# A change to a kernel

A Trainium2 kernel in raw Bass. Each change is traced through the code before it is run; then its result is given, and at the end why.

## The inputs

From the reference program:

~~~python
D_MODEL = 1024
BATCH = 1
SEQ = 512
DEPTH = 1
HEAD_DIM = 64
NSA_HEADS = 8
NSA_KV_HEADS = 2
NSA_REP = NSA_HEADS // NSA_KV_HEADS
CMP_LEN = 32
CMP_STRIDE = 16
CMP_HIDDEN = 256
SLC_LEN = 64
SLC_COUNT = 16
WINDOW = 512
DSA_HEADS = 8
KV_LATENT = 128
IDX_HEADS = 8
IDX_DIM = 64
IDX_TOPK_MAX = 256
N_HEADS_TOTAL = NSA_HEADS + DSA_HEADS
MIX_WIDTH = N_HEADS_TOTAL * HEAD_DIM
N_BUCKETS = 32
BUCKET_EXACT = 16
BUCKET_MAX_DIST = 128
N_EXPERTS = 32
TOP_K = 4
D_EXPERT = D_MODEL
SWIGLU_LIMIT = 7.0
SWIGLU_ALPHA = 1.702
MOE_BLOCK = 128
Q_BLOCK = 128
SLC_Q_BLOCK = 32
FORCE_SCORE = 1e4
LN_EPS = 1e-5
RMS_EPS = 1e-6
DEEPNORM_ALPHA = (2 * DEPTH) ** 0.25
DEEPNORM_BETA = (8 * DEPTH) ** -0.25
IN_COLS = sum(IN_SPLITS)
kernel_name = 'hybrid_nsa_dsa_moe_deepnorm_block'
~~~

The reference program's inputs, by name, type and shape:

~~~text
x: float32 [1, 512, 1024]
c: float32 [1, 1024]
w_ada: float32 [1, 1024, 6144]
b_ada: float32 [1, 6144]
w_in: float32 [1, 1024, 2528]
cmp_k_pos: float32 [1, 32, 64]
cmp_k_w1: float32 [1, 2048, 256]
cmp_k_w2: float32 [1, 256, 64]
cmp_v_pos: float32 [1, 32, 64]
cmp_v_w1: float32 [1, 2048, 256]
cmp_v_w2: float32 [1, 256, 64]
ckv_gain: float32 [1, 128]
kidx_gain: float32 [1, 64]
kidx_bias: float32 [1, 64]
w_uk: float32 [1, 8, 128, 64]
w_uv: float32 [1, 8, 128, 64]
nsa_out_gain: float32 [1, 512]
dsa_out_gain: float32 [1, 512]
rel_bias: float32 [32, 16]
w_out: float32 [1, 1024, 1024]
ln1_gain: float32 [1, 1024]
ln1_bias: float32 [1, 1024]
w_router: float32 [1, 1024, 32]
b_router: float32 [1, 32]
w_gate: float32 [1, 32, 1024, 1024]
b_gate: float32 [1, 32, 1024]
w_up: float32 [1, 32, 1024, 1024]
b_up: float32 [1, 32, 1024]
w_down: float32 [1, 32, 1024, 1024]
b_down: float32 [1, 32, 1024]
ln2_gain: float32 [1, 1024]
ln2_bias: float32 [1, 1024]
~~~

## The kernel

This version passes the check below. Parts that the changes do not touch are left out, as marked.

~~~python
import math
from contextlib import ExitStack
import concourse.bass as bass
import numpy as np
from concourse import mybir
T = 512
D = 1024
P = 128
QT = T // P
KC = D // P
DH = 64
NH = 8
NG = 2
CMP_LEN, CMP_STRIDE = 32, 16
NCMP = (T - CMP_LEN) // CMP_STRIDE + 1
LC = CMP_LEN * DH // P
FH = 256
TOPK_KEYS = min(256, T // 4)
NE = 32
TOPK_EXP = 4
BIG = 1e30
ALPHA = 2 ** 0.25
N_BUCKETS = 32
EW = 1024
MW = 896
IN_COLS = 2528
W_IN_MOVES = [(896, 2048, 128), (1152, 2176, 152), (1816, 2328, 128), (2456, 2456, 72), (1944, 1536, 512)]
# ... lines 28 to 30 left out
QN, KCC, VCC, KSC, KWC, QD, QI, NAT = 0, 512, 640, 768, 896, 1024, 1536, 2048
NATW = 480
N_VS, N_VW, N_GATE, N_CKV, N_KI, N_WI = 0, 128, 256, 280, 408, 472
SLC, WIN, DSA = 0, 1, 2
STEPS = [(b, p, q) for p in range(4) for q in range(QT) for b in (SLC, WIN)]
STEPS += [(DSA, p, q) for p in range(4, NH) for q in range(QT)]
NS = len(STEPS)
CP = 32
NKK = 56
GT = 32
NX = 128
NXL = NX + 4
NOWHERE = 4096
C_ID, C_TRI, C_IOTA, C_CMASK, C_CAUS, C_TV, C_W = 0, 128, 256, 384, 512, 640, 644
M_J, M_IOTA, M_TIE, M_THR, M_K, M_PAR, M_E, M_W = 0, 1, 33, 66, 82, 210, 338, 339
FIRST_A, FIRST_B = 0, 1
RATE, LEAD, AFTER = 0.72, -0.5, 0.5
CHOSEN_FIRST, CHOSEN = 4, 20
STEP, NONE_LEFT, OUT, LEFT = 256.0, 128.0, -6000.0, 8192.0
def build_layer(nc, a, out):
    f32, bf16, i32, u32 = mybir.dt.float32, mybir.dt.bfloat16, mybir.dt.int32, mybir.dt.uint32
    ALU, ACT, AX = mybir.AluOpType, mybir.ActivationFunctionType, mybir.AxisListType
    ds = bass.ds
    ctx = ExitStack()
    with ctx:
        def sb(name, shape, dt=f32):
            return ctx.enter_context(nc.sbuf_tensor(name, shape, dt))
        def sem(name):
            return ctx.enter_context(nc.semaphore(name))
# ... lines 60 to 68 left out
        def part(first, *shape):
            n = 1
            for s in shape:
                n *= s
            v = att[:, first:first + n]
            if len(shape) == 2:
                v = v.rearrange("p (a b) -> p a b", a=shape[0])
            return v
# ... lines 77 to 92 left out
        X = pa[:, 2048:4096].rearrange("p (s g t) -> p s g t", s=2, g=NG)
        PT = ringf[:, 16384:19456].rearrange("p (u h n) -> p u h n", u=3, h=2)
# ... lines 95 to 139 left out
        banks = ctx.enter_context(nc.psum_tensor("banks", [P, 8, 512], f32))
        bank = [banks[:, n, :] for n in range(8)]
        YB = [(bank[m], bank[n]) for m, n in ((7, 0), (1, 2), (3, 4), (1, 2))]
        XB = [(bank[m], bank[n]) for m, n in ((4, 5), (6, 7), (2, 3), (4, 5))]
        e_d = nc.dram_tensor("bias_by_distance", (16, EW), f32).ap()
# ... lines 145 to 159 left out
        TG = cb[:, 0:198].bitcast(bf16).rearrange("p (q e n) -> p q e n", q=QT, n=3)
        posr = cb[:, 200:332].rearrange("p (q n) -> p q n", q=QT)
        moe_cst = cb[:, 332:365]
        iota4 = moe_cst[:, M_IOTA:M_IOTA + GT].unsqueeze(1).to_broadcast([P, 4, GT])
        TGk = cb[:, 365:377].bitcast(bf16).rearrange("p (q n) -> p q n", q=QT)
        ends_i = cb[:, 445:448].bitcast(i32)
        slot_tok, backv, warm = cb[:, 409:410], cb[:, 410:411], cb[:, 411:412]
        land_i, item_i = ([ms[:, 400 * v + c:400 * v + c + w].bitcast(i32) for v in range(2)] for c, w in ((0, NX + 2), (136, NXL)))
        perm_i, done_i, done7_i, base_i = ([ms[:, 400 * v + c:400 * v + c + NE].bitcast(i32) for v in range(2)] for c in (272, 304, 336, 368))
# ... lines 169 to 178 left out
        m8 = ringf[:, 22208:22240].rearrange("p (q n) -> p q n", q=QT)
        rsm = ringf[:, 22240:22272].rearrange("p (n q) -> p n q", q=QT)
        tc = ringf[0:NE, 22272:22272 + M_W - M_TIE]
        tie, thr = tc[:, 0:33], tc[:, M_THR - M_TIE:M_THR - M_TIE + 16]
        kth, parity = tc[:, M_K - M_TIE:M_K - M_TIE + NX], tc[:, M_PAR - M_TIE:M_PAR - M_TIE + NX]
        ecol = tc[:, M_E - M_TIE:M_E - M_TIE + 1]
        steps = ringf[0:NE, 22592:23120].rearrange("p (e k) -> p e k", k=16)
        n33, key = ringf[0:NE, 23120:23153], ringf[0:NE, 23160:23193]
        tA, tB, tC = (ringf[0:NE, 23200 + 32 * n:23232 + 32 * n] for n in range(3))
        ccol = [ringf[0:NE, 23296 + n:23297 + n] for n in range(24)]
        other_row, curve = (ringf[0:NE, 22592 + 64 * n:22624 + 64 * n] for n in range(2))
        gap_row, chosen_row, square_row, rises = (cst[0:NE, 512 + NE * n:544 + NE * n] for n in range(4))
        nearest, taken = misc[0:NE, 800:801], misc[0:NE, 801:802]
        second2, rest2, size2, place2, before2, start2, ending2, order2, start1, moved = (misc[0:NE, 802 + n:803 + n] for n in range(10))
        kth7, parity7 = (banks[0:NE, 7, 128 * n:128 * n + 128] for n in range(2))
        place7, part7, ident7 = (banks[0:NE, 7, 256 + NE * n:288 + NE * n] for n in range(3))
        size_row = cb[0:NE, 413:445]
        starts2 = misc[0:NE, 768:800]
        items2 = identb[0:NE, :]
        loads2, diag2 = (cb[0:NE, 377 + 16 * n:393 + 16 * n].bitcast(bf16) for n in range(2))
        cols2, one2 = cb[0:NE, 198:200].bitcast(bf16), cb[0:NE, 412:413].bitcast(bf16)
        trib = identb
        gcl = cst[:, 0:256]
        sig, ucl = (bank[n][:, 0:256] for n in (5, 6))
        yb, xg = (misc[:, 256 * n:256 * n + 256] for n in range(2))
        hTe = misc[:, 512:768].rearrange("p (k t) -> p k t", k=KC)
        brow = ms[:, 0:1536].rearrange("p (b n) -> p b n", b=2)
        actT = ms[:, 1536:1792].rearrange("p (q c t) -> p q c t", q=4, c=2)
        OH = ms[:, 1792:2048].bitcast(bf16).rearrange("p (q n) -> p q n", q=QT)
        def GU(b, k, m):
            return arena[:, 24 * b + 2 * k + m, :]
        def DN(b, q, c):
            return arena[:, 24 * b + 16 + 2 * q + c, :]
        acc = ringf[:, 0:4096].rearrange("p (q n) -> p q n", q=QT)
        ft = ringf[:, 4096:8192].rearrange("p (q n) -> p q n", q=QT)
        ada_d = nc.dram_tensor("conditioning", (3, D), f32).ap()
        h2_d = nc.dram_tensor("moe_input", (4 * T, D // 4), f32).ap()
        acc_d = nc.dram_tensor("moe_output", (4 * T, D // 4), f32).ap()
        h2_rows = h2_d.rearrange("(t j) n -> t (j n)", j=4)
        acc_rows = acc_d.rearrange("(t j) n -> t (j n)", j=4)
        bias_d = nc.dram_tensor("expert_bias", (4 * NE, 768), f32).ap()
        bias_rows_d = bias_d.rearrange("(e j) n -> e j n", j=4)
        loads = {}
        def loaded(name):
            if name not in loads:
                loads[name] = sem("ld_" + name)
            return loads[name]
        chain_s = {k: sem("own_" + k) for k in ("dve", "act", "pool")}
        s_bias = sem("bias_table_ready")
# ... lines 228 to 275 left out
        s_rows2, s_pos2 = sem("table_rows_ready"), sem("table_products_done")
# ... lines 277 to 300 left out
        NPJ = len(proj)
        def w_in_part(col):
            return 0 if col >= NAT else 1 if col >= QI else 4 if col >= QD else 2 if col >= KCC else 3
        def last_step(p):
            return 8 * p + 7 if p < 4 else 4 * p + 19
        def bias_rows(p):
            return (p, p + 4) if p < 4 else (2 * p, 2 * p + 1)
        def half_of(h):
            return slice(h * DH, (h + 1) * DH)
        def index_bank(n):
            return 4 if n % 2 == (n >= 8) else 6
        def pj_scale(i):
            return -0.125 if (i >= 12) else None
        def pj_wait(eng, i):
            if i < 8:
                eng.wait_ge(s_pev[i % 2], i // 2 + 1)
            else:
                eng.wait_ge(s_pev[1], i - 3)
# ... lines 319 to 321 left out
        def _(sp):
            def load(name, dst, src):
                sp.dma_start(dst, src).then_inc(loaded(name), 16)
            def row_load(n, src):
                dst = rows[n] if n < 5 else arena[:, 19 + n, :]
                load("rows", dst, src.to_broadcast([P, D]))
            def ada_load(n):
                c0 = (2, 2, 4, 4, 3, 3, 5, 5)[n] * D + (n % 2) * 512
                load(f"ada{n // 2}", ada_half[n], a["w_ada"][0, :, c0:c0 + 512].rearrange("(k p) n -> p k n", p=P))
# ... lines 331 to 364 left out
            def masters(p):
                for half in range(2):
                    skewed = bass.AP(tensor=e_d.tensor, offset=bias_rows(p)[half] * EW + MW - T, ap=[[1, P], [1, T]])
                    load(f"master{p % 2}", master[:, 2 * (p % 2) + half, :], skewed)
            def masters_after(p):
                sp.wait_ge(s_ttr, 2 * last_step(p) + 2)
                masters(p + 2)
# ... lines 372 to 406 left out
            def row_of(first, n):
                return first + n if type(first) is int else ds(first + n, 1)
            def gate_up_load(k, e, first, m):
                dst = arena[:, row_of(first, 2 * k + m), :]
                if type(first) is not int:
                    dst = dst.rearrange("p a n -> p (a n)")
                src = a["w_up" if m else "w_gate"][0, e].rearrange("a (p k) n -> k p (a n)", k=KC)[k]
                sp.dma_start(dst, src).then_inc(s_wg[k], 16)
            def down_load(q, e, first, ready=None):
                rows2 = slice(first + 16 + 2 * q, first + 18 + 2 * q) if type(first) is int else ds(first + (16 + 2 * q), 2)
                src = a["w_down"][0, e].rearrange("a (p q c) n -> q p (a c) n", q=4, c=2)[q]
                sp.dma_start(arena[:, rows2, :], src).then_inc(s_wd[q] if ready is None else ready, 16)
            def bias_load(sem_, c0, c1, e, b):
                dst = brow[1:P:GT, b, c0:c1]
                if type(b) is not int:
                    dst = dst.rearrange("p a n -> p (a n)")
                sp.dma_start(dst, bias_rows_d[e, :, c0:c1].rearrange("a j n -> (a j) n")).then_inc(sem_, 16)
# ... lines 424 to 450 left out
            def second(k):
                if k < 4:
                    sp.wait_ge(s_wg[k], 32)
                for m in range(2):
                    gate_up_load(k, eB, 24, m)
            for k in (2, 4, 5, 6, 7):
                second(k)
            def rows_out(q):
                sp.wait_ge(s_h2, q + 1)
                sp.dma_start(h2_rows[q * P:(q + 1) * P, :], h2[:, q % 2, :]).then_inc(s_h2st[q % 2], 16)
                sp.wait_ge(s_x1, q + 1)
                sp.dma_start(acc_rows[q * P:(q + 1) * P, :], x1[:, q, :]).then_inc(s_zst, 16)
# ... lines 463 to 563 left out
            def link(ins):
                own[0] += 1
                ins.then_inc(chain_s["pool"], 1)
                pool.wait_ge(chain_s["pool"], own[0])
# ... lines 568 to 605 left out
            def gather(ready, free):
                pool.wait_ge(s_idx, ready)
                if free is not None:
                    pool.wait_ge(s_xe, free)
                pool.sem_inc(s_past, 1)
                pool.indirect_dma_start(xg, None, h2_d, bass.IndirectOffsetOnAxis(ap=idx_g, axis=0),
                                        bounds_check=4 * T - 1, oob_is_err=False).then_inc(s_g, 16)
            def nowhere(before):
                if before:
                    pool.wait_ge(s_sc, 16 * before)
                pool.indirect_dma_start(acc_d, bass.IndirectOffsetOnAxis(ap=idx_s, axis=0), yb, None,
                                        bounds_check=4 * T - 1, oob_is_err=False, compute_op=ALU.add).then_inc(s_sc, 16)
            def scatter(moved, weighted, landed):
                pool.wait_ge(s_ix, moved)
                pool.wait_ge(s_yb, weighted)
                pool.wait_ge(s_sc, landed)
                pool.sem_inc(s_past, 1)
                pool.indirect_dma_start(acc_d, bass.IndirectOffsetOnAxis(ap=idx_s, axis=0), yb, None,
                                        bounds_check=4 * T - 1, oob_is_err=False, compute_op=ALU.add).then_inc(s_sc, 16)
# ... lines 625 to 645 left out
        def _(pe):
# ... lines 647 to 657 left out
            def x_transposes(q):
                for k in range(KC):
                    last = nc.tensor.transpose(XB[q][k // 4][:, (k % 4) * P:(k % 4 + 1) * P], xn[:, q, k * P:(k + 1) * P], ident)
                last.then_inc(s_xT, 1)
# ... lines 662 to 675 left out
            def index_pair(n):
                q, hp = n // 4 + 1, n % 4
                for hh in range(2):
                    last = nc.tensor.matmul(bank[index_bank(n) + hh][:, 0:(q + 1) * P], qiT[half_of(hh), hp, q * P:(q + 1) * P],
                                            kiT[half_of(hh), 0:(q + 1) * P], start=True, stop=True)
                last.then_inc(s_is, 1)
# ... lines 682 to 778 left out
            def quarters_part(i, m):
                if m == 0:
                    pe.wait_ge(loaded(f"ada{i}"), 48)
                    pe.wait_ge(s_qev, i + 1)
                for k in (2 * m, 2 * m + 1):
                    for j in range(4):
                        last = nc.tensor.matmul(bank[7][32 * j:32 * j + 32, 0:256], siluc[:, k:k + 1].to_broadcast([P, 32]),
                                                ada_half[2 * i + j // 2][:, k, (j % 2) * 256:(j % 2 + 1) * 256],
                                                start=(k == 0), stop=(k == KC - 1))
                if m == 3:
                    last.then_inc(s_quart, 1)
# ... lines 790 to 803 left out
            def roots_spread(n):
                pe.wait_ge(s_rt, n + 1)
                for q in range(QT):
                    last = nc.tensor.matmul(bank[4 if n else 7][:, q * P:(q + 1) * P], rst[:, q:q + 1].to_broadcast([P, P]), ident,
                                            start=True, stop=True)
                last.then_inc(s_rb, 1)
            def mixed(q, n, k0, k1):
                for k in range(k0, k1):
                    pe.wait_ge(s_mix, k + 1 if k >= 4 else 4)
                    last = nc.tensor.matmul(YB[q][n][:, :], mixT[:, k, q * P:(q + 1) * P], w_out[:, k, n * 512:(n + 1) * 512],
                                            start=(k == 0), stop=(k == KC - 1))
                if k1 == KC:
                    last.then_inc(s_y, 1)
# ... lines 817 to 835 left out
            def logits(s):
# ... lines 837 to 847 left out
                for half in range(2):
# ... lines 849 to 851 left out
                    else:
                        lhs, rhs = qnT[hs, p, q * P:(q + 1) * P], (ksT if b == SLC else kwT)[hs, 0:n]
                    nc.tensor.matmul(bank[(2 * s + half) % 3][:, 0:n], lhs, rhs, start=not masked, stop=True).then_inc(s_S, 1)
            def transposes(s):
                q = STEPS[s][2]
                pe.wait_ge(s_nrm, 2 * s + 2)
                if s:
                    pe.wait_ge(s_Tev, s)
                for half in range(2):
                    for kb in range(q + 1):
                        last = nc.tensor.transpose(bank[3 + half][:, kb * P:(kb + 1) * P], Sb[:, s % 4, half, kb * P:(kb + 1) * P], ident)
                last.then_inc(s_T, 1)
# ... lines 864 to 909 left out
            def router_transposes(q):
                pe.wait_ge(s_h2, q + 1)
                if q >= 2:
                    pe.wait_ge(s_rTev, 2 * q - 2)
                b = 3 if q % 2 else 5
                for k in range(KC):
                    last = nc.tensor.transpose(bank[b + k // 4][:, (k % 4) * P:(k % 4 + 1) * P], h2[:, q % 2, k * P:(k + 1) * P], ident)
                last.then_inc(s_rT, 1)
            def router_logits(q):
                pe.wait_ge(s_rTev, 2 * q + 2)
                for k in range(KC):
                    last = nc.tensor.matmul(bank[7 if q < 3 else 0][:, q * NE:(q + 1) * NE], h2T[q][:, k, :], w_rt[:, k, :], start=(k == 0), stop=(k == KC - 1))
                last.then_inc(s_rl, 1)
# ... lines 923 to 953 left out
            def slots():
                for q in range(QT):
                    last = nc.tensor.matmul(bank[4][:, 0:6], OH[:, q, :], TGk[:, q, :], start=(q == 0), stop=(q == QT - 1))
                last.then_inc(s_rtm, 1)
# ... lines 958 to 965 left out
            def strip(j):
                return slice(GT * j, GT * j + GT)
            def quarter(j):
                return slice(256 * j, 256 * j + 256)
            def two(v):
                return v.rearrange("p (m n) -> p m n", m=2)
            def gate_up(b, k, landed):
                pe.wait_ge(s_wg[k], landed)
                for j in range(4):
                    last = nc.tensor.matmul(two(bank[2 * b][strip(j), :]), hTe[:, k, :],
                                            arena[:, 24 * b + 2 * k:24 * b + 2 * k + 2, quarter(j)],
                                            start=False, stop=(k == KC - 1), skip_group_check=True)
                last.then_inc(s_a if k == KC - 1 else s_gu, 1)
            def down(b, q, landed):
                pe.wait_ge(s_wd[q], landed)
                for c in range(2):
                    for j in range(4):
                        last = nc.tensor.matmul(bank[2 * b + 1][strip(j), 0:256], actT[:, q, c, :], DN(b, q, c)[:, quarter(j)],
                                                start=False, stop=(q == 3 and c == 1), skip_group_check=True)
                last.then_inc(s_c if q == 3 else s_dn, 1)
            def down_begins(b, landed, ready):
                pe.wait_ge(s_at, ready)
                pe.wait_ge(s_db, ready)
                for q in (0, 1):
                    down(b, q, landed)
# ... lines 991 to 1000 left out
            def land(m, v):
                return pe.value_load(land_i[v][0:1, ds(m, 1)], min_val=0, max_val=NE - 1)
            def table_products(v):
                pe.wait_ge(s_rows2, v + 1)
                nc.tensor.matmul(bank[4][:, 32:64], one2[:, 0:1].to_broadcast([NE, P]), diag2, start=True, stop=True)
                nc.tensor.matmul(bank[4][0:1, 64:192], cols2[:, 0:1], items2, start=True, stop=True)
                nc.tensor.matmul(bank[4][0:1, 192:320], cols2[:, 1:2], items2, start=True, stop=True)
                nc.tensor.matmul(bank[4][0:1, 320:352], cols2[:, 0:1], loads2, start=True, stop=True)
                nc.tensor.matmul(bank[4][0:1, 352:384], cols2[:, 2:3], loads2, start=True, stop=True)
                nc.tensor.matmul(bank[4][0:1, 384:416], cols2[:, 3:4], loads2, start=True, stop=True).then_inc(s_pos2, 1)
            def next_slots(m):
                pe.wait_ge(s_oh, m + 3)
                pe.wait_ge(s_idx, m + 2)
                slots()
            def gate_up_begins(b, m, at):
                pe.wait_ge(s_gb, m + 1)
                pe.wait_ge(s_xe, m + 1)
                for k in range(6):
                    gate_up(b, k, at * 32 + 32)
            def second_half(b, m, at, at1):
                down_begins(1 - b, at1 * 16 + 16, m)
                for k in (6, 7):
                    gate_up(b, k, at * 32 + 32)
            def rest_of_down(b, at):
                for q in (2, 3):
                    down(b, q, at * 16 + 16)
            next_slots(0)
            gate_up_begins(1, 1, 1)
            second_half(1, 1, 1, 0)
            next_slots(1)
            rest_of_down(0, 0)
            gate_up_begins(0, 2, 0)
            second_half(0, 2, 0, 1)
            rest_of_down(1, 1)
            table_products(0)
            gate_up_begins(1, 3, 1)
            next_slots(2)
            second_half(1, 3, 1, 0)
            pe.wait_ge(s_tables, 1)
            n_items = pe.value_load(ends_i[0:1, 0:1], min_val=NE, max_val=NX)
            n_pairs = pe.value_load(ends_i[0:1, 1:2], min_val=NE // 2, max_val=NX // 2)
            def two_items(i, v):
                next_slots(i * 2 - 1)
                rest_of_down(0, land(i * 2 - 2, v))
                at = land(i * 2, v)
                gate_up_begins(0, i * 2, at)
                at1 = land(i * 2 - 1, v)
                second_half(0, i * 2, at, at1)
                next_slots(i * 2)
                rest_of_down(1, at1)
                after = land(i * 2 + 1, v)
                gate_up_begins(1, i * 2 + 1, after)
                second_half(1, i * 2 + 1, after, at)
            with pe.Fori(2, 5) as i:
                two_items(i, 0)
            table_products(1)
            two_items(5, 0)
            pe.wait_ge(s_tables, 2)
# ... lines 1059 to 1069 left out
        def _(act):
# ... lines 1071 to 1080 left out
            def projected(i):
                act.wait_ge(s_proj, i + 1)
                dst = proj[i][2]
                src = bank[i % 4][:, 0:dst.shape[-1]]
                sc = pj_scale(i)
                nc.scalar.activation(dst, src, ACT.Copy, scale=1.0 if sc is None else sc).then_inc(s_pev[1], 1)
            def relu_pair(n):
                w = (n // 4 + 2) * P
                act.wait_ge(s_is, n + 1)
                if n >= 2:
                    act.wait_ge(s_isc, 2 * n - 2)
                nc.scalar.activation(rel[:, n % 2, :, 0:w], banks[:, index_bank(n):index_bank(n) + 2, 0:w], ACT.Relu).then_inc(s_relu, 1)
            def after_projection(i):
                if i == 3:
# ... lines 1095 to 1132 left out
            def pair_out(p):
                if p < 4:
                    act.wait_ge(s_O, p + 1)
                else:
                    act.wait_ge(s_PV, last_step(p) + 1)
                nc.scalar.activation(mixT[:, p, :], bank[5 + p % 2][:, :], ACT.Copy).then_inc(s_oev, 1)
            def beside(s):
                if s in (2, 4):
                    g = (s - 2) // 2
                    act.wait_ge(s_cSub, g + 1)
                    nc.scalar.activation(Pc[g], Pc[g], ACT.Exp, scale=-1.0).then_inc(s_cExp, 1)
                if s in (7, 9):
                    g = (s - 7) // 2
                    act.wait_ge(s_cT, g + 1)
                    nc.scalar.activation(PcT[g], bank[7 - g][:, :], ACT.Copy).then_inc(s_cTev, 1)
                for p in range(NH - 1):
                    if s == last_step(p) + 4:
                        pair_out(p)
            for s in range(NS + 2):
# ... lines 1152 to 1158 left out
                if s >= 2:
                    n = (STEPS[s - 2][2] + 1) * P
                    act.wait_ge(s_T, s - 1)
                    if s >= 5:
                        act.wait_ge(s_PV, s - 4)
                    nc.scalar.activation(PT[:, (s - 2) % 3, :, 0:n], banks[:, 3:5, 0:n], ACT.Copy).then_inc(s_Tev, 1)
            pair_out(NH - 1)
            def h2T_evac(q):
                act.wait_ge(s_rT, q + 1)
                if q == 3:
                    act.wait_ge(s_rl, 1)
                b = 3 if q % 2 else 5
                for n in range(2):
                    nc.scalar.activation(h2T[q][:, 4 * n:4 * n + 4, :], bank[b + n][:, :].rearrange("p (k t) -> p k t", k=4), ACT.Copy).then_inc(s_rTev, 1)
# ... lines 1173 to 1183 left out
            def sigmoid(read, free):
                act.wait_ge(s_gdr, read)
                act.wait_ge(s_pr, free)
                nc.scalar.activation(sig, gcl, ACT.Sigmoid, scale=1.702).then_inc(s_sig, 1)
            def next_sigmoid(m):
                act.wait_ge(s_sig, m)
                nc.scalar.activation(warm, moe_cst[:, M_J:M_J + 1], ACT.Sigmoid)
                sigmoid(m + 1, m + 1)
# ... lines 1192 to 1201 left out
            def link(ins):
                own[0] += 1
                ins.then_inc(chain_s["act"], 1)
                act.wait_ge(chain_s["act"], own[0])
            def root(q, scale):
                nc.scalar.activation(lnr[:, 0, q:q + 1], lnr[:, 0, q:q + 1], ACT.Sqrt, scale=scale).then_inc(s_lr, 1)
# ... lines 1208 to 1218 left out
        def _(dve):
            own = [0]
            def link(ins):
                own[0] += 1
                ins.then_inc(chain_s["dve"], 1)
                dve.wait_ge(chain_s["dve"], own[0])
# ... lines 1225 to 1234 left out
            nc.vector.tensor_copy(cbias[:, 25:41, :], bank[7][:, 0:128].rearrange("p (n h) -> p n h", h=NH))
            nc.vector.tensor_copy(cbias[:, 41:NKK, :], bank[7][:, 128:136].unsqueeze(1).to_broadcast([P, NKK - 41, NH])).then_inc(s_cbsb, 1)
            dve.wait_ge(s_ada, 1)
            dve.wait_ge(loaded("bada"), 32)
            cols = bank[7][:, :].rearrange("p (j c r) -> p c j r", j=4, c=4)[:, :, :, 0]
            def four(v):
                return v.rearrange("p (c j) -> p c j", c=2)
# ... lines 1242 to 1300 left out
            def gelu_argument():
                dve.wait_ge(s_hid, 1)
                link(nc.vector.tensor_copy(gelu, bank[4][:, 0:FH]))
                link(nc.vector.tensor_tensor(gt1, gelu, gelu, ALU.mult))
                link(nc.vector.tensor_scalar(gt1, gt1, 0.044715, 1.0, ALU.mult, ALU.add))
                nc.vector.tensor_tensor(gt1, gt1, gelu, ALU.mult).then_inc(s_ga, 1)
            def gelu_product():
                dve.wait_ge(s_gt, 1)
                link(nc.vector.tensor_scalar(gt1, gt1, 0.5, 0.5, ALU.mult, ALU.add))
                nc.vector.tensor_tensor(gelu, gelu, gt1, ALU.mult).then_inc(s_gel, 1)
# ... lines 1311 to 1361 left out
            def quads(v):
                return v.rearrange("p (q j c) -> p q j c", q=QT, j=4)
            def cmp_shift(g):
                dve.wait_ge(s_cS, 1)
                cb = bass.AP(tensor=cbias[:, :, :].tensor, offset=31 * NH + 4 * g,
                             ap=[list(cbias[:, :, :].ap[0]), [8 * NH, QT], [1, 4], [-NH, CP]])
                link(nc.vector.tensor_tensor(quads(Pc[g]), quads(bank[7 - g][:, :]), cb, ALU.add))
                link(nc.vector.tensor_reduce(cm[:, 0, :, :], quads(Pc[g]), AX.X, ALU.min))
                nc.vector.tensor_tensor(quads(Pc[g]), quads(Pc[g]), cm[:, 0, :, :].unsqueeze(3).to_broadcast([P, QT, 4, CP]),
                                        ALU.subtract).then_inc(s_cSub, 1)
            def cmp_sum(g):
                dve.wait_ge(s_cExp, g + 1)
                cmask = cst[:, C_CMASK:C_CMASK + QT * CP].rearrange("p (q c) -> p q c", q=QT).unsqueeze(2).to_broadcast([P, QT, 4, CP])
                link(nc.vector.tensor_tensor(quads(Pc[g]), quads(Pc[g]), cmask, ALU.mult))
                link(nc.vector.tensor_reduce(cm[:, 1, :, :], quads(Pc[g]), AX.X, ALU.add))
            def cmp_weight(g):
                link(nc.vector.scalar_tensor_tensor(cm[:, 2, :, :], cm[:, 1, :, :], 0.0, cm[:, 1, :, :], ALU.is_equal, ALU.add))
                link(nc.vector.reciprocal(cm[:, 3, :, :], cm[:, 2, :, :]))
                gates = gsig[:, :, 12 * g:12 * g + 12].rearrange("p q (j b) -> p q j b", b=3)[:, :, :, 0]
                link(nc.vector.tensor_tensor(cm[:, 3, :, :], cm[:, 3, :, :], gates, ALU.mult))
                nc.vector.tensor_tensor(quads(Pc[g]), quads(Pc[g]), cm[:, 3, :, :].unsqueeze(3).to_broadcast([P, QT, 4, CP]),
                                        ALU.mult).then_inc(s_cN, 1)
            def quarters_used(n):
                dve.wait_ge(loaded("ada_bias"), 256)
                dve.wait_ge(s_quart, n + 2)
                nc.vector.scalar_tensor_tensor(ada_part[:, n, :] if n < 3 else G2, bank[7][:, 0:256], 0.0 if n == 2 else 1.0,
                                               ada_bias[:, n, :], ALU.add, ALU.add).then_inc(s_qev, 1)
            def mean_squares(n):
                dve.wait_ge(s_ss, n + 1)
                link(nc.vector.tensor_scalar(msq, bank[3 if n else 7][:, 0:QT], 1.0 / 512, 1e-6, ALU.mult, ALU.add))
                link(nc.vector.tensor_scalar(rst.bitcast(i32), msq.bitcast(i32), -0.5, float(0x5f3759df), ALU.mult, ALU.add))
            def newton(last):
                link(nc.vector.tensor_tensor(rtmp, rst, rst, ALU.mult))
                link(nc.vector.scalar_tensor_tensor(rtmp, rtmp, -0.5, msq, ALU.mult, ALU.mult))
                ins = nc.vector.scalar_tensor_tensor(rst, rtmp, 1.5, rst, ALU.add, ALU.mult)
                if last:
                    ins.then_inc(s_rt, 1)
                else:
                    link(ins)
            def scaled(n, first, end):
                dve.wait_ge(s_rb, n + 1)
                for k in range(4 * n + first, 4 * n + end):
                    nc.vector.scalar_tensor_tensor(mixT[:, k, :], mixT[:, k, :], og[:, k:k + 1], bank[4 if n else 7][:, :],
                                                   ALU.mult, ALU.mult).then_inc(s_mix, 1)
# ... lines 1406 to 1437 left out
            def statistics(src, q):
                for half in range(2):
                    last = nc.vector.bn_stats(lnst[:, q, half * 6:(half + 1) * 6], src[:, half * 512:(half + 1) * 512])
                link(last)
                link(nc.vector.bn_aggr(lnmv[:, q, :], lnst[:, q, :].rearrange("p (a b) -> p a b", a=2)))
                return nc.vector.tensor_scalar(lnr[:, 0, q:q + 1], lnmv[:, q, 1:2], 1e-5, None, ALU.add)
            def choices():
# ... lines 1445 to 1451 left out
                fourth = m8[:, qs, 3:4].to_broadcast([P, n, NE])
                nc.vector.tensor_tensor(ex4[:, qs, :], lgs, m8[:, qs, 0:1].to_broadcast([P, n, NE]), ALU.subtract).then_inc(s_rnm, 1)
                nc.vector.tensor_tensor(equal, lgs, fourth, ALU.is_equal)
                link(nc.vector.tensor_tensor(chosen, lgs, fourth, ALU.is_gt))
# ... lines 1456 to 1462 left out
            def choice(q):
                dve.wait_ge(s_rl, q + 1)
                link(nc.vector.tensor_tensor(lg[:, q, :], bank[0][:, q * NE:(q + 1) * NE], b_rt, ALU.add))
                link(nc.vector.max(m8[:, q, :], lg[:, q, :]))
                nc.vector.tensor_scalar(rsm[:, 0, q:q + 1], m8[:, q, 0:1], -1.0, None, ALU.mult).then_inc(s_rnm, 1)
                nc.vector.tensor_scalar(eq4[:, q, :], lg[:, q, :], m8[:, q, 3:4], None, ALU.is_equal)
                link(nc.vector.tensor_scalar(sel[:, q, :], lg[:, q, :], m8[:, q, 3:4], 0.0, ALU.is_gt, ALU.add, accum_out=rsm[:, 1, q:q + 1]))
                nc.vector.tensor_scalar(rsm[:, 2, q:q + 1], rsm[:, 1, q:q + 1], -1.0, float(TOPK_EXP), ALU.mult, ALU.add)
                link(nc.vector.tensor_tensor_scan(cum4[:, q, :], cone[:, 0:NE], eq4[:, q, :], 0.0, ALU.mult, ALU.add))
                link(nc.vector.scalar_tensor_tensor(cum4[:, q, :], cum4[:, q, :], rsm[:, 2, q:q + 1], eq4[:, q, :], ALU.is_le, ALU.mult))
                link(nc.vector.tensor_tensor(sel[:, q, :], sel[:, q, :], cum4[:, q, :], ALU.add))
                nc.vector.tensor_copy(selb[:, q, :], sel[:, q, :]).then_inc(s_selb, 1)
            dve.wait_ge(loaded("x"), 32)
            dve.wait_ge(loaded("rows"), 80)
            for q in range(QT):
                if q == 3:
                    nc.vector.memset(TG, 0.0)
                    nc.vector.memset(posr, -1e4)
                    nc.vector.memset(TGk, -float(NOWHERE))
                    nc.vector.memset(val, 0.0)
                    link(nc.vector.memset(backv, 0.0))
                    for q2 in range(QT):
                        nc.vector.tensor_copy(TGk[:, q2, 0:1], cst[:, C_TV:C_TV + 1])
# ... lines 1486 to 1499 left out
                link(nc.vector.reciprocal(lnr[:, 1, q:q + 1], lnr[:, 0, q:q + 1]))
                nc.vector.tensor_scalar(t, t, lnmv[:, q, 0:1], lnr[:, 1, q:q + 1], ALU.subtract, ALU.mult).then_inc(s_xh, 1)
                dve.wait_ge(s_xh, q + 1)
                if q == 0:
                    dve.wait_ge(s_ab, 1)
                if q >= 2:
                    dve.wait_ge(s_h2st[q % 2], 16)
                    dve.wait_ge(s_rT, q - 1)
                link(nc.vector.tensor_tensor(h2[:, q % 2, :], t, sc2r, ALU.mult))
                nc.vector.tensor_tensor(h2[:, q % 2, :], h2[:, q % 2, :], sh2r, ALU.add).then_inc(s_h2, 1)
            dve.wait_ge(loaded("w_rt"), 32)
            def rows_transposed(landed):
                dve.wait_ge(s_g, landed)
                nc.vector.transpose(hTe, xg.rearrange("p (t k) -> p k t", k=KC)).then_inc(s_xe, 1)
            def activations_transposed(ready, free):
                dve.wait_ge(s_act, ready)
                dve.wait_ge(s_c, free)
                nc.vector.transpose(actT, gcl.rearrange("p (t q c) -> p q c t", q=4, c=2)).then_inc(s_at, 1)
            def one_hot_rows(e):
                for q in range(QT):
                    last = nc.vector.tensor_scalar(OH[:, q, :].rearrange("p (j t) -> p j t", j=4), iota4, posr[:, q, e], backv, ALU.subtract, ALU.is_equal)
                return last
            def one_hot_weights(e):
                nc.vector.tensor_scalar(backv, backv, -0.5 * GT, None, ALU.add)
                nc.vector.tensor_copy(TGk[:, :, 3:6], TG[:, :, e, :].rearrange("p q a n -> p q (a n)")).then_inc(s_oh, 1)
            def one_hot(e):
                one_hot_rows(e)
                one_hot_weights(e)
            def moved_on(summed, before, after, weighted):
                dve.wait_ge(s_idx, summed)
                dve.wait_ge(s_ws, before)
                nc.vector.tensor_copy(held, val[:, 0:3, :]).then_inc(s_val, 1)
                dve.wait_ge(s_val, after)
                dve.wait_ge(s_yb, weighted)
                nc.vector.tensor_copy(val[:, 1:4, :], held).then_inc(s_ws, 1)
            def slot_values(done, after):
                dve.wait_ge(s_rtm, done)
                nc.vector.tensor_reduce(val[:, 0, 1:2], bank[4][:, 3:6], AX.X, ALU.add)
                nc.vector.tensor_reduce(slot_tok, bank[4][:, 0:3], AX.X, ALU.add).then_inc(s_val, 1)
                dve.wait_ge(s_val, after)
                nc.vector.tensor_scalar(idx_g, slot_tok, 4.0, moe_cst[:, M_J:M_J + 1], ALU.mult, ALU.add)
                nc.vector.tensor_scalar(val[:, 0, 0:1], slot_tok, 4.0, moe_cst[:, M_J:M_J + 1], ALU.mult, ALU.add).then_inc(s_idx, 1)
            def scatter_indices(moved, landed):
                dve.wait_ge(s_ws, moved)
                dve.wait_ge(s_sc, landed)
                nc.vector.tensor_copy(idx_s, val[:, 3, 0:1]).then_inc(s_ix, 1)
            def weighted(b, moved, free):
                dve.wait_ge(s_ws, moved)
                dve.wait_ge(s_sc, free)
                nc.vector.scalar_tensor_tensor(yb, bank[2 * b + 1][:, 0:256], val[:, 3, 1:2], G2, ALU.mult, ALU.mult).then_inc(s_yb, 1)
            def gate_up_bias(b, landed, read):
                dve.wait_ge(s_bg, landed)
                dve.wait_ge(s_urd, read)
                dve.sem_inc(s_dpast, 1)
                nc.vector.stream_shuffle(bank[2 * b][:, :], brow[:, b, 0:512], [1] * GT).then_inc(s_gb, 1)
            def down_bias(b, landed, read):
                dve.wait_ge(s_bd, landed)
                dve.wait_ge(s_yb, read)
                dve.sem_inc(s_dpast, 1)
                nc.vector.stream_shuffle(bank[2 * b + 1][:, 0:256], brow[:, b, 512:768], [1] * GT).then_inc(s_db, 1)
            def load_of(m, v):
                return dve.value_load(land_i[v][0:1, ds(m, 1)], min_val=0, max_val=NE - 1) * 16 + 16
            def expert_of(m, v):
                return ds(dve.value_load(item_i[v][0:1, ds(m, 1)], min_val=0, max_val=NE), 1)
            choices()
            choice(3)
            dve.wait_ge(loaded("cst"), 48)
            nc.vector.tensor_copy(idx_s, moe_cst[:, M_J:M_J + 1])
            dve.sem_inc(s_ws, 1)
            dve.sem_inc(s_pr, 1)
            dve.sem_inc(s_act, 1)
            dve.sem_inc(s_c, 1)
            dve.sem_inc(s_yb, 2)
            nc.vector.tensor_copy(kth7, kth)
            nc.vector.tensor_copy(parity7, parity)
            nc.vector.tensor_copy(ident7, ident[0:NE, 0:NE])
            nc.vector.memset(one2, 1.0)
            link(nc.vector.tensor_tensor(key, tie, tie, ALU.mult))
            nc.vector.tensor_scalar(key, key, 1e6, 1.0, ALU.is_gt, ALU.add)
            dve.wait_ge(s_pos, 1)
            link(nc.vector.scalar_tensor_tensor(cum4, bank[5][:, 0:128].rearrange("p (q e) -> p q e", q=QT), 1e4, sel, ALU.add, ALU.mult))
            link(nc.vector.tensor_scalar(cum4, cum4, -1e4, None, ALU.add))
            nc.vector.tensor_copy(posr[:, :, FIRST_A], cum4[:, :, FIRST_A])
            link(nc.vector.tensor_scalar(posr[:, :, FIRST_B], cum4[:, :, FIRST_B], 0.5 * GT, None, ALU.add))
            first = slice(FIRST_A, FIRST_A + 1)
            one_hot_rows(first).then_inc(s_selb, 1)
            dve.wait_ge(s_pos, 2)
            link(nc.vector.tensor_reduce(slot_tok, bank[4][:, 0:3], AX.X, ALU.add))
            nc.vector.tensor_scalar(idx_g, slot_tok, 4.0, moe_cst[:, M_J:M_J + 1], ALU.mult, ALU.add)
            nc.vector.tensor_scalar(val[:, 0, 0:1], slot_tok, 4.0, moe_cst[:, M_J:M_J + 1], ALU.mult, ALU.add).then_inc(s_idx, 1)
            dve.wait_ge(s_rex, 2)
            link(nc.vector.tensor_tensor(ex4, ex4, sel, ALU.mult))
            link(nc.vector.tensor_reduce(rsm[:, 3, :], ex4, AX.X, ALU.add))
            link(nc.vector.reciprocal(rsm[:, 4, :], rsm[:, 3, :]))
            link(nc.vector.tensor_tensor(ex4, ex4, rsm[:, 4, :].unsqueeze(2).to_broadcast([P, QT, NE]), ALU.mult))
            for n in range(3):
                link(nc.vector.tensor_copy(TG[:, :, 0:NE, n], ex4))
                if n < 2:
                    link(nc.vector.tensor_tensor(ex4, ex4, TG[:, :, 0:NE, n], ALU.subtract))
            one_hot_weights(first)
            dve.wait_ge(s_qev, 5)
# ... lines 1601 to 1604 left out
            dve.wait_ge(s_val, 1)
            one_hot(slice(FIRST_B, FIRST_B + 1))
            moved_on(1, 1, 2, 2)
            gate_up_bias(1, 32, 0)
            (rank, cum, total, inA1, sumA, gap, fill, inA, turn, second, place, nA, rest, nB, pairs, kcol, ends_at, passed) = ccol[0:18]
            n_row, key_row, key_col, n_col = n33[:, 0:NE], key[:, 0:NE], key[:, NE:NE + 1], n33[:, NE:NE + 1]
            def total_where(mask, dst):
                link(nc.vector.tensor_tensor_reduce(out=tC, in0=mask, in1=n_row, scale=1.0, scalar=0.0,
                                                    op0=ALU.mult, op1=ALU.add, accum_out=dst))
            def row_of(col, dst):
                link(nc.vector.transpose(dst, col.to_broadcast([NE, NE])))
            def values_in_turn(m):
                moved_on(m + 2, m + 2, m * 2 + 4, m + 1)
                slot_values(m + 3, m * 2 + 5)
            def body_front(b, m, here, landed, bias_landed):
                dve.wait_ge(s_a, m + 1)
                dve.wait_ge(s_pr, m + 1)
                nc.vector.tensor_scalar(gcl, bank[2 * b][:, 0:256], 7.0, None, ALU.min).then_inc(s_gdr, 1)
                dve.wait_ge(s_act, m + 1)
                nc.vector.tensor_scalar(ucl, bank[2 * b][:, 256:512], 7.0, -7.0, ALU.min, ALU.max).then_inc(s_urd, 1)
                rows_transposed(here)
                if type(m) is not int or m != 2:
                    values_in_turn(m)
                dve.wait_ge(s_gdr, m + 1)
                dve.wait_ge(s_sig, m + 1)
                nc.vector.tensor_tensor(gcl, sig, gcl, ALU.mult).then_inc(s_pr, 1)
                dve.wait_ge(s_urd, m + 1)
                dve.wait_ge(s_pr, m + 2)
                nc.vector.scalar_tensor_tensor(gcl, ucl, 1.0, gcl, ALU.add, ALU.mult).then_inc(s_act, 1)
                activations_transposed(m + 2, m + 1)
                down_bias(b, bias_landed, m + 1)
            def body_back(m, landed, v=1):
                if type(m) is int and m == 2:
                    tables_kept(0)
                    one_hot(expert_of(4, v))
                    values_in_turn(m)
                if type(m) is int and m == 9:
                    tables_kept(1)
                if type(m) is int and m == 0:
                    one_hot(slice(FIRST_B, FIRST_B + 1))
                elif type(m) is not int or m > 1:
                    one_hot(expert_of(m + 3, v))
                scatter_indices(m + 3, landed)
            def switching_curve():
                nc.vector.tensor_scalar(kcol, ecol, NE + 1.0, None, ALU.add)
                link(nc.vector.scalar_tensor_tensor(ends_at, cum, RATE, rank, ALU.mult, ALU.subtract))
                link(nc.vector.scalar_tensor_tensor(ends_at, second, 1e3, ends_at, ALU.mult, ALU.add))
                link(nc.vector.tensor_scalar(ends_at, ends_at, LEAD - RATE / 2 - AFTER, None, ALU.add))
                row_of(ends_at, curve)
                link(nc.vector.tensor_scalar(tC, curve, kcol, 0.0, ALU.is_lt, ALU.add, accum_out=passed))
                link(nc.vector.tensor_scalar(passed, passed, kcol, 1.0 / RATE, ALU.add, ALU.mult))
                link(nc.vector.tensor_scalar(passed, passed, 12288.0 - LEAD / RATE, -12288.0, ALU.add, ALU.add))
                row_of(passed, curve)
                nc.vector.tensor_tensor(rises[:, 0:NE - 1], curve[:, 1:NE], curve[:, 0:NE - 1], ALU.subtract)
            def gaps_begun():
                nc.vector.tensor_scalar(other_row, tA, 128.0 - (NE - 1) + 0.5, OUT, ALU.is_le, ALU.mult)
                link(nc.vector.scalar_tensor_tensor(gap_row, tie[:, 0:NE], 1.0 / 1024, n_row, ALU.mult, ALU.add))
                link(nc.vector.tensor_tensor(gap_row, gap_row, other_row, ALU.add))
                link(nc.vector.tensor_scalar(gap_row, gap_row, n_row[:, FIRST_B:FIRST_B + 1], curve[:, 0:1], ALU.add, ALU.subtract))
            def choose(k):
                link(nc.vector.tensor_tensor_reduce(out=square_row, in0=gap_row, in1=gap_row, scale=-1.0, scalar=-NONE_LEFT * NONE_LEFT,
                                                    op0=ALU.mult, op1=ALU.max, accum_out=nearest))
                link(nc.vector.tensor_scalar(chosen_row, square_row, nearest, None, ALU.is_equal))
                link(nc.vector.tensor_tensor_reduce(out=part7, in0=chosen_row, in1=size_row, scale=1.0, scalar=0.0,
                                                    op0=ALU.mult, op1=ALU.add, accum_out=taken))
                link(nc.vector.scalar_tensor_tensor(gap_row, chosen_row, STEP * (k + 1), gap_row, ALU.mult, ALU.add))
                link(nc.vector.tensor_scalar(gap_row, gap_row, taken, rises[:, k:k + 1], ALU.add, ALU.subtract))
            def order_so_far():
                link(nc.vector.tensor_tensor(part7, gap_row, gap_row, ALU.mult))
                link(nc.vector.tensor_scalar(part7, part7, NONE_LEFT * NONE_LEFT, None, ALU.is_lt))
                link(nc.vector.scalar_tensor_tensor(square_row, part7, LEFT, gap_row, ALU.mult, ALU.add))
                link(nc.vector.tensor_tensor(square_row, square_row, place7, ALU.max))
                link(nc.vector.tensor_tensor_reduce(out=part7, in0=square_row, in1=ident7, scale=1.0, scalar=0.0,
                                                    op0=ALU.mult, op1=ALU.add, accum_out=place2))
            def table_rows():
                order_so_far()
                link(nc.vector.tensor_scalar(part7, square_row, place2, None, ALU.is_lt))
                link(nc.vector.tensor_tensor_reduce(out=part7, in0=part7, in1=size_row, scale=1.0, scalar=0.0,
                                                    op0=ALU.mult, op1=ALU.add, accum_out=before2))
                link(nc.vector.scalar_tensor_tensor(start2, before2, 2.0, rest2, ALU.mult, ALU.add))
                nc.vector.tensor_tensor(moved, start2, start1, ALU.subtract)
                link(nc.vector.transpose(starts2, start2.to_broadcast([NE, NE])))
                link(nc.vector.scalar_tensor_tensor(ending2, size2, 2.0, start2, ALU.mult, ALU.add))
                nc.vector.tensor_scalar(items2, kth7, start2, None, ALU.is_ge)
                link(nc.vector.tensor_scalar(part7, starts2, start2, 0.0, ALU.is_lt, ALU.add, accum_out=order2))
                nc.vector.tensor_scalar(diag2, ident7, moved, None, ALU.mult)
                nc.vector.tensor_scalar(loads2, kth7[:, 0:NE], order2, None, ALU.is_equal)
                link(nc.vector.scalar_tensor_tensor(items2, kth7, ending2, items2, ALU.is_lt, ALU.mult))
                nc.vector.tensor_copy(cols2[:, 1:2], order2)
                nc.vector.tensor_scalar(cols2[:, 2:3], start2, -1.0, None, ALU.add)
                nc.vector.tensor_copy(start1, start2)
                nc.vector.scalar_tensor_tensor(items2, parity7, second2, items2, ALU.is_equal, ALU.mult).then_inc(s_rows2, 1)
            def tables_kept(v):
                dve.wait_ge(s_pos2, v + 1)
                starts, items, lands = bank[4][:, 32:64], bank[4][0:1, 64:64 + NX], bank[4][0:1, 192:192 + NX]
                experts, before_it, streams = (bank[4][0:1, 320 + NE * n:352 + NE * n] for n in range(3))
                nc.vector.memset(item_i[v][0:1, NX:NXL], NE)
                nc.vector.memset(land_i[v][0:1, NX:NX + 2], 0)
                nc.vector.tensor_scalar(item_i[v][0:1, 0:NX], items, float(NE), None, ALU.add)
                nc.vector.tensor_scalar(perm_i[v][0:1, :], experts, float(NE), None, ALU.add)
                nc.vector.tensor_copy(land_i[v][0:1, 0:NX], lands)
                nc.vector.tensor_scalar(done_i[v][0:1, :], before_it, 0.0, None, ALU.max)
                nc.vector.tensor_scalar(done7_i[v][0:1, :], before_it, 0.0, 7.0, ALU.max, ALU.mult)
                nc.vector.tensor_copy(base_i[v][0:1, :], streams)
                nc.vector.scalar_tensor_tensor(posr[:, :, 0:NE], starts.unsqueeze(1).to_broadcast([P, QT, NE]), 16.0, posr[:, :, 0:NE],
                                               ALU.mult, ALU.add).then_inc(s_tables, 1)
                dve.wait_ge(s_tables, v + 1)
            link(nc.vector.tensor_tensor(steps, bank[6][0:NE, 0:NE + 1].unsqueeze(2).to_broadcast([NE, NE + 1, 16]),
                                         thr.unsqueeze(1).to_broadcast([NE, NE + 1, 16]), ALU.is_gt))
            link(nc.vector.tensor_reduce(n33, steps, AX.X, ALU.add))
            link(nc.vector.tensor_tensor(n33, n33, key, ALU.max))
            rows_transposed(16)
            slot_values(2, 3)
            one_hot(first)
            nc.vector.tensor_reduce(total, n_row, AX.X, ALU.add)
            link(nc.vector.scalar_tensor_tensor(key, n33, float(NE), tie, ALU.mult, ALU.add))
# ... lines 1721 to 1725 left out
            total_where(tA, sumA)
            link(nc.vector.scalar_tensor_tensor(gap, total, 0.5, sumA, ALU.mult, ALU.subtract))
            link(nc.vector.tensor_scalar(fill, rank, gap, float(NE - 1), ALU.add, ALU.is_ge))
            link(nc.vector.scalar_tensor_tensor(fill, rank, NE - 1.5, fill, ALU.is_lt, ALU.mult))
# ... lines 1730 to 1739 left out
            nc.vector.tensor_copy(cols2[:, 3:4], second)
            nc.vector.tensor_scalar(start1, ecol, float(FIRST_B - NE), None, ALU.is_equal)
            link(nc.vector.tensor_scalar(tB, tA, NE - 0.5, None, ALU.is_lt))
            total_where(tB, nA)
            nc.vector.scalar_tensor_tensor(nB, nA, -1.0, total, ALU.mult, ALU.add)
            link(nc.vector.tensor_scalar(rest, nA, -2.0, 1.0, ALU.mult, ALU.add))
            link(nc.vector.tensor_tensor(pairs, nA, nB, ALU.max))
            nc.vector.tensor_tensor(rest2, rest, second, ALU.mult)
            nc.vector.tensor_copy(ends_i[0:1, 1:2], pairs[0:1, :])
            nc.vector.tensor_scalar(ends_i[0:1, 0:1], pairs[0:1, :], 2.0, None, ALU.mult)
            switching_curve()
            gaps_begun()
            nc.vector.tensor_copy(posr[:, :, FIRST_B + 1:NE], cum4[:, :, FIRST_B + 1:NE]).then_inc(s_below, 1)
            body_front(0, 0, 32, 32, 16)
            body_back(0, 32)
            gate_up_bias(0, 16, 1)
            for k in range(3):
                choose(k)
            body_front(1, 1, 48, 32, 32)
            body_back(1, 32)
            weighted(0, 4, 32)
            gate_up_bias(1, 32, 2)
            choose(3)
            table_rows()
            body_front(0, 2, 64, 48, 16)
            body_back(2, 48, 0)
            weighted(1, 5, 48)
            gate_up_bias(0, load_of(4, 0), 3)
            def item(b, m, v):
                body_front(b, m, m * 16 + 32, m * 16 + 16, load_of(m, v))
                body_back(m, m * 16 + 16, v)
                weighted(1 - b, m + 3, m * 16 + 16)
                gate_up_bias(b, load_of(m + 2, v), m + 1)
            for m in range(3, 9):
                item(m % 2, m, 0)
                for k in range(3 * m - 5, min(3 * m - 2, CHOSEN)):
                    choose(k)
            table_rows()
            item(1, 9, 0)
            n_items = dve.value_load(ends_i[0:1, 0:1], min_val=NE, max_val=NX)
# ... lines 1780 to 1788 left out
            for q in range(QT):
# ... lines 1790 to 1794 left out
                link(nc.vector.reciprocal(lnr[:, 1, q:q + 1], lnr[:, 0, q:q + 1]))
                link(nc.vector.scalar_tensor_tensor(t, acc[:, q, :], lnmv[:, q, 0:1], ln2g, ALU.add if q else ALU.subtract, ALU.mult))
                nc.vector.scalar_tensor_tensor(t, t, lnr[:, 1, q:q + 1], ln2b, ALU.mult, ALU.add).then_inc(s_fo, 1)
        blocks.close()
# ... lines 1799 to 1829 left out
def kernel(**inputs):
# ... lines 1831 to 1834 left out
    for name, value in list(inputs.items()) + list(constants().items()):
        value = np.ascontiguousarray(value)
        arrays[f"in_{name}"] = value
        aps[name] = nc.dram_tensor(f"in_{name}", value.shape, mybir.dt.from_np(value.dtype), kind="ExternalInput").ap()
    out = nc.dram_tensor("out", (1, T, D), mybir.dt.float32, kind="ExternalOutput").ap()
# ... lines 1840 to 1843 left out
~~~

## The check

Each version is built for the chip and then run in the instruction-level simulator with its race detector on. The run must end, and the outputs must be finite and agree with the reference within bounds. A version can fail by a data race, a semaphore race, a deadlock, NaN or inf, wrong values, a read of memory that it has not written, or a refusal by the build. The simulator fills memory that was never written with NaN and refuses most reads of bytes that still belong to an earlier tile.

## Change 1, to the kernel above

~~~diff
--- before.py
+++ after.py
@@ -1029,12 +1029,12 @@
             second_half(1, 1, 1, 0)
             next_slots(1)
             rest_of_down(0, 0)
+            table_products(0)
             gate_up_begins(0, 2, 0)
             second_half(0, 2, 0, 1)
+            next_slots(2)
             rest_of_down(1, 1)
-            table_products(0)
             gate_up_begins(1, 3, 1)
-            next_slots(2)
             second_half(1, 3, 1, 0)
             pe.wait_ge(s_tables, 1)
             n_items = pe.value_load(ends_i[0:1, 0:1], min_val=NE, max_val=NX)
@@ -1623,8 +1623,7 @@
                 dve.wait_ge(s_act, m + 1)
                 nc.vector.tensor_scalar(ucl, bank[2 * b][:, 256:512], 7.0, -7.0, ALU.min, ALU.max).then_inc(s_urd, 1)
                 rows_transposed(here)
-                if type(m) is not int or m != 2:
-                    values_in_turn(m)
+                values_in_turn(m)
                 dve.wait_ge(s_gdr, m + 1)
                 dve.wait_ge(s_sig, m + 1)
                 nc.vector.tensor_tensor(gcl, sig, gcl, ALU.mult).then_inc(s_pr, 1)
@@ -1634,15 +1633,13 @@
                 activations_transposed(m + 2, m + 1)
                 down_bias(b, bias_landed, m + 1)
             def body_back(m, landed, v=1):
-                if type(m) is int and m == 2:
+                if type(m) is int and m == 1:
                     tables_kept(0)
-                    one_hot(expert_of(4, v))
-                    values_in_turn(m)
                 if type(m) is int and m == 9:
                     tables_kept(1)
                 if type(m) is int and m == 0:
                     one_hot(slice(FIRST_B, FIRST_B + 1))
-                elif type(m) is not int or m > 1:
+                else:
                     one_hot(expert_of(m + 3, v))
                 scatter_indices(m + 3, landed)
             def switching_curve():
@@ -1753,14 +1750,13 @@
             body_front(0, 0, 32, 32, 16)
             body_back(0, 32)
             gate_up_bias(0, 16, 1)
-            for k in range(3):
+            for k in range(CHOSEN_FIRST):
                 choose(k)
+            table_rows()
             body_front(1, 1, 48, 32, 32)
-            body_back(1, 32)
+            body_back(1, 32, 0)
             weighted(0, 4, 32)
             gate_up_bias(1, 32, 2)
-            choose(3)
-            table_rows()
             body_front(0, 2, 64, 48, 16)
             body_back(2, 48, 0)
             weighted(1, 5, 48)
~~~

### Trace

1. The diff, hunk by hunk.
   - PE sequence: `table_products(0)` moves up to directly after `next_slots(1)` and `rest_of_down(0, 0)`. `next_slots(2)` moves before `rest_of_down(1, 1)`. Touched: bank 4 columns 0:6 and 32:416, and `s_rows2`, `s_pos2`, `s_oh`, `s_idx`, `s_rtm`.
   - `body_front`: the exception for m = 2 goes, so every m calls `values_in_turn(m)`. Touched: bank 4 reads, `val`, `idx_g`, `s_val`, `s_ws`, `s_idx`.
   - `body_back`: `tables_kept(0)` moves from m = 2 to m = 1, and m = 1 now also makes a one-hot. Touched: `posr`, `item_i[0]`, `s_tables`, `s_oh`.
   - DVE sequence: four `choose` calls and `table_rows()` now come before `body_front(1, ...)`, and `body_back(1, 32, 0)` takes v = 0. Touched: `gap_row`, bank 7, `items2`, `loads2`, `diag2`, `cols2`, `s_rows2`.

2. Does `s_oh` still line up? The increments come from `one_hot_weights(first)` (1), `one_hot(FIRST_B)` (2), `one_hot(first)` (3), `body_back(0)` (4) and the new call in `body_back(1)` (5). Then `body_back(2)` makes 6 with item 5. `next_slots(m)` waits for m + 3: 3, 4, 5. Before the change, the fifth was the call with `expert_of(4)` at m = 2. The order of items stays 4, 5, so the counts agree.

3. Does `s_idx` line up? The first block gives 1, `slot_values(2, 3)` gives 2, `values_in_turn(0)` 3, `values_in_turn(1)` 4 and `values_in_turn(2)` 5. `next_slots(2)` wants 4, met in `body_front(1)`. `values_in_turn(2)` is `moved_on(4, 4, 8, 3)`. `s_ws` is 1 from `dve.sem_inc(s_ws, 1)`, then 2, 3, 4 after item 1. `s_yb` is 2 initially and 3 after `weighted(0, 4, 32)`, which precedes `body_front(0, 2, ...)`. No wait here is short.

4. Can the new order deadlock? DVE in `body_back(1)` waits on `dve.wait_ge(s_pos2, v + 1)`. PE reaches `table_products(0)` after `next_slots(1)`, which needs `s_oh` 4 and `s_idx` 3, both from item 0. Its `s_rows2` wait needs `table_rows()`, issued by DVE before `body_front(1)`. PE then waits in `gate_up_begins(0, 2, 0)` for `s_gb` 3 and `s_xe` 3; `gate_up_bias(0, 16, 1)` and `rows_transposed(48)` give them without waiting for that PE work. `second_half(0, 2, 0, 1)` needs `s_at` and `s_db` at 2, which `body_front(1)` gives. `next_slots(2)` needs `s_oh` 5 from `body_back(1)`. `body_front(0, 2, ...)` waits for `s_a` 3 from that `second_half` and `s_rtm` 5 from `next_slots(2)`. No cycle appears in the printed lines.

5. Do the tables hold data when first read? `expert_of(4, 0)` reads `item_i[0]` after `tables_kept(0)` in the same `body_back(1)`, and that function ends with `dve.wait_ge(s_tables, v + 1)`. `body_back` defaults to v = 1, so the added argument 0 is needed and is given. `posr` is shifted in that function before the one-hot reads it. Written before read.

6. Is overwriting `OH` and `TGk` at m = 1 safe against PE? `slots()` number 4 reads them, and `slot_values(4, 7)` in `body_front(1)` has waited on `s_rtm` 4. The overwrite follows on DVE, so that read is complete.

7. Bank 4 is shared by `slots()` (columns 0:6), `table_products` (32:416) and the DVE reads of both. Who separates them now? Take the end of the tables first. `tables_kept(0)` reads columns 32:416, and the next PE write is `next_slots(2)`, waiting for `s_oh` 5. That increment follows the `s_tables` wait on DVE, so this pair is ordered.

8. Now the beginning. `next_slots(1)` writes bank 4 columns 0:6 and raises `s_rtm` to 4. The DVE reader is `values_in_turn(1)`: `slot_values(4, 7)` executes
   `nc.vector.tensor_reduce(val[:, 0, 1:2], bank[4][:, 3:6], ...)` and `nc.vector.tensor_reduce(slot_tok, bank[4][:, 0:3], ...)`.
   After `next_slots(1)` PE runs `rest_of_down(0, 0)`, whose only waits are `pe.wait_ge(s_wd[q], 16)` for weights of the first load. It then meets `pe.wait_ge(s_rows2, v + 1)` with value 1. Is `s_rows2` 1 raised after those two reads? `table_rows()` now stands before `body_front(1, 1, 48, 32, 32)`, so its `.then_inc(s_rows2, 1)` comes before the reads in DVE order.

9. Could another wait carry the order? The reads finish with increments on `s_val` and later `s_idx` 4. PE waits on neither before `table_products(0)`: `next_slots(1)` wanted only `s_idx` 3, and `s_idx` 4 is first awaited in `next_slots(2)`, which stands later in the PE queue. `s_gb` 3 and `s_xe` 3 also come after `table_products(0)`, and neither covers the reads, because `gate_up_bias(0, 16, 1)` precedes `body_front(1, 1, 48, 32, 32)` and, in it, `rows_transposed(here)` precedes `values_in_turn(m)`. On the DVE side, `slot_values` waits for `s_rtm` 4 and not for `s_pos2`. So the matmuls into `bank[4][:, 32:64]` and `bank[4][0:1, 64:416]` and the two reduces have no order either way.

10. Does it matter that the columns differ? The Trainium skill's page on PSUM states that TensorE writing and VectorE reading one bank × quadrant at the same time collide even on disjoint columns, that hardware does not arbitrate, and that the guard must go by bank × quadrant. The first product writes 128 partitions (`to_broadcast([NE, P])`) and the reduces read 128, so all four quadrants are shared.

11. Was this pair ordered before? Formerly `table_rows()` followed `body_back(1, 32)`, so `s_rows2` 1 implied that item 1's reduces were done. The next `slots()` stood after the products, and item 2's reads stood after `tables_kept(0)`. The removed exception for m = 2 kept item 2's reads there. The later pair keeps this shape: `table_rows()` after item 8, then `table_products(1)` before `two_items(5, 0)`. Only the first table loses its guard.

12. Remaining places. `table_rows` writes `items2` (an alias of `identb`) one item earlier; the position products that use `trib` are awaited through `s_pos`, though part of that code is left out. Bank 7 gets no PE write in this stretch. `choose(0..3)` runs in the same order with the same data.

13. Weighing: counts, values and termination look sound. The fault is the unordered bank 4 pair, PE `table_products(0)` against DVE `slot_values` of item 1. No semaphore orders it on any schedule, and timing makes it near: the products wait only for a signal raised before item 1's front half. The race detector is expected to report it as a PSUM bank conflict, before any wrong number.

Verdict before the run: it fails with a data race (chance of passing: 8 in 100).

### Result

The version failed with a data race.

~~~text
PsumBankConflict: PSUM bank conflict (core 0): DVE READ(banks) and the earlier PE WRITE(banks) both use PSUM bank 4, partitions 0-31, and nothing orders them: the earlier instruction is PE instruction #1404 and engine DVE is only synchronized with PE instructions through #1387.
Prior Instruction I-3072 :  PE Matmult wait:S[table_rows_ready]>=1 out=[dt.float32@banks_set+2080:[[4096, 128], [1, 32]]] in=[dt.bfloat16@cbias_set+786:[[896, 32], [1, 32]], dt.bfloat16@cbias_set+824:[[896, 32], [0, 128]]] start_tensor_calc=True stop_tensor_calc=True tile_size=(32, 128) tile_position=(0, 0) 
Current Instruction I-6117 : DVE TensorReduce wait:S[slots_done]>=4 out=[dt.float32@misc_set+833:[[848, 128], [1, 1]]] in=[dt.float32@banks_set+2051:[[4096, 128], [1, 3]]] op=AluOpType.add axis=AxisListType.X 
~~~

## Trying a fix

Steps 8 to 10 found this fault. PE #1404 is the first product of `table_products(0)`: offset 2080 is bank 4, column 32. The DVE reduce at 2051 reads columns 3:6 for item 1. DVE's `slots_done` wait covers PE only through #1387. A PE wait for `s_idx` 4 supplies the missing order.

~~~diff
--- before.py
+++ after.py
@@ -1030,4 +1030,5 @@
             next_slots(1)
             rest_of_down(0, 0)
+            pe.wait_ge(s_idx, 4)
             table_products(0)
             gate_up_begins(0, 2, 0)
~~~

`s_idx` 4 is raised after both item 1 reduces. `body_front(1)` reaches it with `s_a` 2 and `s_rtm` 4, which PE has already issued, so the wait should not deadlock. `tables_kept(0)` still follows through `s_pos2`, and `next_slots(2)` through `s_oh` 5. The second table already has its order. The remaining risk is the left-out Pool, ACT and SP code, or an alias exposed by the earlier `table_rows()`; the counts printed make that modest. Chance of passing: 86 in 100.

The patched version passed the check.

The patched version passed, which bears out the `s_idx` wait; it was not run on a chip. The patch cures the fault and keeps every move of the change. It gives up overlap: the products and `gate_up_begins(0, 2, 0)` behind them now wait for item 1's `slot_values(4, 7)`. By the printed lines, `table_rows()` between `body_front(1, 1, 48, 32, 32)` and `body_back(1, 32, 0)` would order the pair too; no run tried it.

## Why change 1 failed

Two engines are kept apart in PSUM by bank and quadrant, whatever the columns. The rule is that of the Trainium skill's page on PSUM, and the check enforces it. Before the change, `table_rows()` stood behind `body_back(1, 32)`, so the signal for the products also said that item 1's reads were over.

On a chip, where the two overlap in time, the skill page gives `PSUM_COLLISION` and wrong data for the reader. How often that happens was not run.

The trace in hindsight. The forecast before the first run was right and the cause is the one reported. Steps 8 and 9 decided it, and they hold. The `s_gb` value of 3 in step 4 needs one `gate_up_bias` that is not among the printed calls, so it rests on left-out lines. So does step 12 on `trib` and bank 7. The first run stopped at the conflict and left step 4's freedom from deadlock open. The patched version ran to its end with the rest of the change in place and one more PE wait, and no second fault showed.

To carry over. When a producer's signal and its matmuls move earlier past another user of the same PSUM bank, check that semaphores still order every read and write of that bank by another engine against the moved writes, by bank and quadrant even where the columns are disjoint.
